# A change to a kernel

A Trainium2 kernel in raw Bass for eight cores. Each change is traced through the code before it is run; then its result is given, and at the end why.

## The inputs

From the reference program:

~~~python
D_MODEL = 1024
BATCH = 16
SEQ = 256
DEPTH = 2
DEC_BATCH = 8
DEC_SEQ = 2048
GRID_W = 64
CHUNK = 64
H_A = 4
DK_A = 128
DV_A = 128
D_A = H_A * DV_A
H_B = 4
DK_B = 128
DV_B = 128
D_B = H_B * DV_B
D_MIX = D_A + D_B
D_FF = 2816
ROPE_BASE = 10000.0
EPS = 1e-6
GATE_FLOOR = 1e-12
IN_SIZES = [H_A * DK_A, H_A * DK_A, H_A * DK_A, D_A, D_A, H_B * DK_B, H_B * DK_B, D_B, D_B]
IN_OFFSETS = [int(v) for v in np.cumsum(IN_SIZES)[:-1]]
D_IN = int(sum(IN_SIZES))
def setup_inputs(seed: int = 0) -> dict:
    key = jax.random.key(seed)
    ks = jax.random.split(key, 20)
    nrm = lambda k, shape, s: jax.random.normal(k, shape, jnp.float32) * s
    base_logit = jnp.log(2.0 ** (5.0 + jnp.arange(H_B, dtype=jnp.float32)) - 1.0)
    return {
        "x_prompt": nrm(ks[0], (BATCH, SEQ, D_MODEL), 1.0),
        "x_sample": nrm(ks[1], (DEC_BATCH, DEC_SEQ, D_MODEL), 1.0),
        "state_hgrn": nrm(ks[2], (DEC_BATCH, DEPTH, 2, H_A, DK_A, DV_A), 0.5),
        "state_ret": nrm(ks[3], (DEC_BATCH, DEPTH, 2, H_B, DK_B, DV_B), 0.5),
        "c": nrm(ks[4], (DEC_BATCH, D_MODEL), 1.0),
        "c_ctx": nrm(ks[5], (D_MODEL,), 1.0),
        "ada_w": nrm(ks[6], (DEPTH, D_MODEL, 6 * D_MODEL), 0.5 * D_MODEL ** -0.5),
        "ada_b": nrm(ks[7], (DEPTH, 6 * D_MODEL), 0.02),
        "norm_mix": 1.0 + nrm(ks[8], (DEPTH, D_MODEL), 0.05),
        "norm_ffn": 1.0 + nrm(ks[9], (DEPTH, D_MODEL), 0.05),
        "w_in": nrm(ks[10], (DEPTH, D_MODEL, D_IN), D_MODEL ** -0.5),
        "hgrn_lb_logits": nrm(ks[11], (DEPTH, 2, H_A * DK_A), 1.0),
        "hgrn_norm": 1.0 + nrm(ks[12], (DEPTH, D_A), 0.05),
        "ret_decay_logit": base_logit[None, None, :] + nrm(ks[13], (DEPTH, 2, H_B), 0.1),
        "ret_norm": 1.0 + nrm(ks[14], (DEPTH, D_B), 0.05),
        "w_out": nrm(ks[15], (DEPTH, D_MIX, D_MODEL), D_MIX ** -0.5),
        "w_up": nrm(ks[16], (DEPTH, D_MODEL, 2 * D_FF), D_MODEL ** -0.5),
        "w_down": nrm(ks[17], (DEPTH, D_FF, D_MODEL), D_FF ** -0.5),
        "norm_final": 1.0 + nrm(ks[18], (D_MODEL,), 0.05),
    }
~~~

## The kernel

This version passes the check below. Parts that the changes do not touch are left out, as marked.

~~~python
import numpy as np
from contextlib import ExitStack
import concourse.bass as bass
import concourse.mybir as mybir
from concourse.bass_utils import run_bass_kernel_spmd
F32 = mybir.dt.float32
BF16 = mybir.dt.bfloat16
AF = mybir.ActivationFunctionType
ALU = mybir.AluOpType
AX = mybir.AxisListType
NCORES = 8
L = 2
D = 1024
KC = 8
# ... lines 15 to 17 left out
TB = 512
NBLK = 5
T = TB * NBLK
SEQP = 256
SEQS = 2048
# ... lines 23 to 31 left out
P_HN = 168
P_RN = 176
P_RD = 184
NPAR = 200
C_M64 = 0
# ... lines 37 to 59 left out
ORDER1 = ((4, 3, 2, 1, 0), (0, 1, 2, 3, 4))
ORDER2 = ((0, 1, 2, 3, 4), (4, 3, 2, 1, 0))
# ... lines 62 to 64 left out
W_H = 0
W_R = 16384
W_HV = 28672
W_RV = 32768
# ... lines 69 to 71 left out
        self.engine = engine
        self.passed = {}
    def wait_ge(self, sem, value):
        if value > self.passed.get(sem.name, 0):
            self.engine.wait_ge(sem, value)
            self.passed[sem.name] = value
# ... lines 78 to 88 left out
def item(j):
    n, i = divmod(j, 5)
    return n % 2, n // 2, i
class Slot:
    def __init__(self, t):
        self.proj, self.gate, self.first, self.second, self.out = (self.at(t - k) for k in (0, 1, 2, 6, 7))
        self.copy, self.end = self.at(t - 3), self.at(t - 8)
# ... lines 96 to 102 left out
    return [(0, 16 + i) if i < 32 else (1, i - 32) for i in (2 * t, 2 * t + 1)]
def slot_groups(l, t):
    w = Slot(t)
    g = []
    if w.proj is not None:
        kind, h, i = item(w.proj)
        rope = ORDER1[l][i] > 0
        if kind == 0:
            g += [(("zf", l, w.proj), "A"), (("zb", l, w.proj), "A")]
        else:
# ... lines 113 to 129 stand in the diff
        g += [(("v0", l, w.gate), by), (("v1", l, w.gate), by)]
    if w.out is not None:
        g.append((("ss", l, w.out), "A"))
    for la, j in ada_of(l, t):
        g.append((("ada", la, j), "D"))
    return g
def layer_steps(l):
    steps = []
    for t in range(44):
        steps.append(("slot", t))
        if l == 1 and t == 0:
            steps.append(("last_norm", 0))
    steps += [("slot", 44), ("out", 0), ("slot", 45), ("norm2", 0), ("up", 0, 0, 11), ("slot", 46),
              ("up", 0, 11, NFF), ("slot", 47)]
    for i in range(NBLK):
        if i > 0:
            steps.append(("up", i, 0, NFF))
# ... lines 147 to 169 left out
    C = Counts()
# ... lines 171 to 294 left out
    kind, h, i = item(s)
    return (l * 4 + h) * 4 + len([b for b in ORDER1[l][:i] if b > 0])
def build_program():
# ... lines 298 to 318 left out
    C, FREE = count_events()
    LOADS = ring_loads()
    es = ExitStack()
    with es:
# ... lines 323 to 329 left out
        RH = sb("rh_s", [128, 30720], BF16)
        Qm = [RH[:, d * T:(d + 1) * T] for d in range(2)]
        Km = [RH[:, (2 + d) * T:(3 + d) * T] for d in range(2)]
        Vh = RH[:, 10240:15360].rearrange("p (c k) -> p c k", k=256)
        R1h = RH[:, 15360:20480].rearrange("p (c k) -> p c k", k=128)
        def rhf(off, n):
            return RH[:, off:off + 2 * n].bitcast(F32)
        SG = [rhf(20480 + d * 4096, TB) for d in range(2)]
        LN = [rhf(20480 + d * 4096 + 1024, TB) for d in range(2)]
        BB = [rhf(20480 + d * 4096 + 2048, TB) for d in range(2)]
        EP = [rhf(20480 + d * 4096 + 3072, TB) for d in range(2)]
        QSB = [rhf(28672 + 1024 * i, TB) for i in range(2)]
        tab = rhf(22528, NTAB)
        tq, tk = RH[:, 20480:20992], RH[:, 20992:21504]
        aq, ak, bq, bk = SG[1], QSB[1], LN[0], LN[1]
        ring = RH[:, 0:NRING * RSLOT].rearrange("p (s k) -> p s k", k=RSLOT)
        act = RH[:, 11264:22528].rearrange("p (j t) -> p j t", t=TB)
        RR = sb("rr_s", [128, 16896], BF16)
        qr, kr = RR[:, 0:T], RR[:, T:2 * T]
        Vr = RR[:, 5120:10240].rearrange("p (c k) -> p c k", k=256)
        R1r = RR[:, 10240:12800].rearrange("p (c k) -> p c k", k=128)
        rw = RR[:, 12800:14848].rearrange("p (t k c) -> p t k c", t=2, c=128)
        rvw = RR[:, 14848:16896].rearrange("p (k c) -> p k c", c=256)
        xbuf = [RH[:, 22528:30720].bitcast(F32).rearrange("p (k t) -> p k t", t=TB)]
        xbuf += [RR[:, 8192 * i:8192 * i + 8192].bitcast(F32).rearrange("p (k t) -> p k t", t=TB) for i in range(2)]
        hw = sb("hw_s", [128, 3, KC, 128], BF16)
        hvw = sb("hvw_s", [128, KC, 256], BF16)
        gw = [sb("gw%d_s" % k, [128, KC, 128], BF16) for k in range(2)]
        KT = {2: sb("kt2_s", [128, 4, 128], BF16), 3: sb("kt3_s", [128, 4, 128], BF16)}
        US = {2: sb("u2_s", [128, 9 * 128], F32), 3: sb("u3_s", [128, 9 * 128], F32)}
        U = {k: US[k][:, :].rearrange("p (c k) -> p c k", k=128) for k in US}
        gate = [US[2][:, 0:TB], US[2][:, TB:2 * TB]]
# ... lines 362 to 367 left out
        sqh = sb("sqh_s", [128, TB], BF16)
        rsh = sb("rsh_s", [128, TB], F32)
        sgg = sb("sgg_s", [128, TB], F32)
        och = sb("och_s", [128, TB], BF16)
        ro = sb("ro_s", [128, 4096], BF16)
        rope = [ro[:, 2048 * i:2048 * i + 2048].bitcast(F32).rearrange("p (a t) -> p a t", a=2) for i in range(2)]
        oc = ro[:, :].rearrange("p (k t) -> p k t", t=TB)
# ... lines 375 to 381 left out
        par = sb("par_s", [128, NPAR], F32)
        cst = sb("cst_s", [128, NCST], F32)
        ident = sb("ident_bf", [128, 128], BF16)
        rmat = sb("rmat_bf", [128, 128], BF16)
# ... lines 386 to 395 left out
        mA = sb("mid_s", [128, 2, 40], F32)
        eA = sb("end_s", [128, 2, 43], F32)
# ... lines 398 to 402 left out
        pO = ps("pO", [128, 512], F32)
# ... lines 404 to 418 left out
        def cs(c0, n=128):
            return cst[:, c0:c0 + n]
# ... lines 421 to 426 left out
        def rev(ap):
            return ap[:, ::-1]
        def c3(ap):
            return ap.rearrange("p (c t) -> p c t", t=64)
# ... lines 431 to 448 left out
        def epos(c):
            return c + 1 if c < 8 else c + 2
# ... lines 451 to 474 left out
        prev_o = before([k[1] for k in C.of if k[0] == "o"])
        hgrn_items = [(l, j) for l in range(L) for j in range(NITEM) if item(j)[0] == 0]
        ret_items = [(l, j) for l in range(L) for j in range(NITEM) if item(j)[0] == 1]
        prev_hgrn, prev_ret = before(hgrn_items), before(ret_items)
# ... lines 479 to 500 left out
        def tensor_program(pe):
            pw = Waiter(pe)
# ... lines 503 to 508 left out
            def wait_bank(key):
                a, d = FREE[key]
                pw.wait_ge(s["pj_act"], a)
                pw.wait_ge(s["pj_dve"], d)
                return bank(key)
            def project(w, src, key, nk=KC):
                po = wait_bank(key)
                for kc in range(nk):
                    i = pe.matmul(po[:, :], lhsT=w[:, kc, :], rhs=src[:, kc, :], start=(kc == 0), stop=(kc == nk - 1))
                i.then_inc(s["pj_full"], 1)
            def ada(l, j, w):
                po = wait_bank(("ada", l, j))
# ... lines 521 to 530 left out
            def values(l, j):
# ... lines 532 to 535 left out
                for half in range(2):
                    key = ("v%d" % half, l, j)
                    po = wait_bank(key)
# ... lines 539 to 544 left out
            def transposes(l, j, stage):
                kind, h, i = item(j)
                d, b = stage_of(l, j, stage)
                key = ("t%d" % stage, l, j)
                j1 = j if stage == 2 else s1_item(l, j)
                if kind == 0:
                    pw.wait_ge(s["Km"], C("Km", (l, j1, d)))
                else:
                    pw.wait_ge(s["kr"], C("kr", (l, j1)))
                src = Km[d] if kind == 0 else kr
                wait_bank(key)
                for c in range(4):
                    m = pe.transpose(bank16(key)[:, c, :], src[:, b * TB + c * 128:b * TB + (c + 1) * 128], ident[:, :])
                m.then_inc(s["pj_full"], 1)
            def state_sums(l, j, stage):
                kind, h, i = item(j)
                d, b = stage_of(l, j, stage)
                v = (Vh if kind == 0 else Vr)[:, b * 4:b * 4 + 4, (h % 2) * 128:(h % 2) * 128 + 128]
                pw.wait_ge(s["pj_act"], C("pj_act", ("t%d" % stage, l, j)))
                if kind == 1 and b > 0:
                    pw.wait_ge(s["pj_dve"], C("pj_dve", vkey(l, j, b, 1)))
                else:
                    pw.wait_ge(s["pj_act"], C("pj_act", vkey(l, j, b, 1)))
                if kind == 1 and b == 0:
                    v = Vp[:, :, (h % 2) * 128:(h % 2) * 128 + 128]
                if (l, j, stage) in prev_chain:
                    pw.wait_ge(s["ch"], C("ch", prev_chain[(l, j, stage)]))
                for c in range(n_chunks(kind)):
                    if kind == 0:
                        q, p0 = c // 2, 64 * (c % 2)
                        m = pe.matmul(pchunk(c), lhsT=KT[stage][p0:p0 + 64, q, :], rhs=v[p0:p0 + 64, q, :],
                                      start=True, stop=True)
                    else:
                        m = pe.matmul(pchunk(c), lhsT=KT[stage][:, c, :], rhs=v[:, c, :], start=True, stop=True)
                m.then_inc(s["p%d" % stage], 1)
            def scores(l, j):
# ... lines 581 to 583 left out
                if kind == 1:
                    pw.wait_ge(s["kr"], C("kr", (l, j1)))
                    pw.wait_ge(s["qr"], C("qr", (l, j1)))
                    po = wait_bank(("a", l, j))
# ... lines 588 to 597 left out
                for d in range(2):
                    for c in range(4):
# ... lines 600 to 605 left out
                        for g in range(2):
                            e0 = 64 * g + 32 - late
# ... lines 608 to 611 left out
            def outputs(l, j):
                kind, h, i = item(j)
                b = ORDER2[l][i]
                d1 = FIRST_DIR[l]
                v = (Vh if kind == 0 else Vr)[:, b * 4:b * 4 + 4, (h % 2) * 128:(h % 2) * 128 + 128]
                if (l, j) in prev_o:
                    pw.wait_ge(s["oc"], C("oc", prev_o[(l, j)]))
                if kind == 0:
                    pw.wait_ge(s["am"], C("am", (l, j, 1)))
                else:
                    pw.wait_ge(s["pj_dve"], C("pj_dve", ("a", l, j)))
                    pw.wait_ge(s["qd"], C("qd", (l, j, 1)))
                    pw.wait_ge(s["pj_dve"], C("pj_dve", vkey(l, j, b, 1)))
                pw.wait_ge(s["R2"], C("R2", (l, s1_item(l, j))))
                for c in range(4):
                    for d in range(2 if kind == 0 else 1):
                        pe.matmul(pO[:, c * 128:(c + 1) * 128], lhsT=v[:, c, :], rhs=Am[d][:, c, :],
                                  start=(c == 0 and d == 0), stop=False)
                n = n_chunks(kind)
                w = TB // n
                R1 = (R1h if kind == 0 else R1r)[:, b * n:(b + 1) * n, :]
                for stage, d in ((2, d1), (3, 1 - d1)):
                    if stage == 3:
                        pw.wait_ge(s["R3"], C("R3", (l, j)))
                    for c in range(n):
                        R = R1 if stage == 2 else R3
                        q = blk(Qm[d], b) if kind == 0 else Qd[d]
                        m = pe.matmul(pO[:, c * w:(c + 1) * w], lhsT=R[:, c if d == 0 else n - 1 - c, :],
                                      rhs=q[:, c * w:(c + 1) * w], start=False, stop=(stage == 3 and c == n - 1))
                m.then_inc(s["o"], 1)
            def slot(l, t):
                w = Slot(t)
                if w.proj is not None:
                    j = w.proj
                    kind, h, i = item(j)
                    b = ORDER1[l][i]
                    hb = hT[:, :, b * TB:(b + 1) * TB]
                    if t < 5:
                        pw.wait_ge(s["h"], C("h", (("n1", 0, i) if l == 0 else ("nn", 0, i), KC - 1)))
                    if kind == 0:
                        pw.wait_ge(hw_in, 16 * (l * 4 + h + 1))
                        project(hw[:, 1, :, :], hb, ("zf", l, j))
                        project(hw[:, 2, :, :], hb, ("zb", l, j))
                    else:
                        pw.wait_ge(rw_in, 16 * (l * 4 + h + 1))
                        project(rw[:, 0, :, :], hb, ("q", l, j))
# ... lines 658 to 692 stand in the diff
            pw.wait_ge(setup_dve, 11)
            pw.wait_ge(ada_first, 16)
            for j in range(16):
                ada(0, j, adf[:, j, :, :])
            for i in range(NBLK):
                for kc in range(KC):
                    square_sum(("n1", 0, i), kc)
            for l in range(L):
                for st in layer_steps(l):
                    if st[0] == "slot":
                        slot(l, st[1])
                    elif st[0] == "out":
                        i = st[1]
                        pw.wait_ge(oc_in, 16 * (l * NBLK + i + 1))
                        for f in range(KC):
                            if f % 2 == 0:
                                w = next_load()
                            project(w_tile(w, f % 2), oc, ("out", l, i, f))
# ... lines 711 to 715 left out
                    elif st[0] == "up":
                        i, j0, j1 = st[1:]
                        b = ORDER2[l][i]
                        pw.wait_ge(s["h"], C("h", (("n2", l, i), KC - 1)))
                        hb = hT[:, :, b * TB:(b + 1) * TB]
                        for j in range(j0, j1):
                            w = next_load()
                            project(w_tile(w, 0), hb, ("gate", l, i, j))
# ... lines 724 to 741 left out
        def scalar_program(ac):
# ... lines 743 to 749 left out
            def full(key):
                aw.wait_ge(s["pj_full"], C("pj_full", key))
                return bank(key)
# ... lines 753 to 795 left out
            def keys_out(l, j, stage):
                kind, h, i = item(j)
                d, b = stage_of(l, j, stage)
                key = ("t%d" % stage, l, j)
                full(key)
                if (l, j) in prev_p[stage]:
                    p = prev_p[stage][(l, j)]
                    aw.wait_ge(s["p%d" % stage], C("p%d" % stage, p))
                if stage == 2 and j == 0:
                    aw.wait_ge(s["nmm"], C("nmm", (("n1", 0, 4) if l == 0 else ("nn", 0, 4), KC - 1)))
                if kind == 1:
                    aw.wait_ge(tables, 32 * (l + 1))
                copy_out(key, KT[stage][:, :, :], bank16(key)[:, :, :],
                         None if kind == 0 else sm(O_KCOL + gcols(l, d, h)))
            def values_out(l, j):
# ... lines 811 to 815 left out
                for half in range(2):
                    dst = Vh[:, b * 4 + 2 * half:b * 4 + 2 * half + 2, :] if kind == 0 else Vp[:, 2 * half:2 * half + 2, :]
                    pv = full(("v%d" % half, l, j))
                    ac.activation(out=dst, in_=pv[:, :].rearrange("p (c k) -> p c k", k=256), func=AF.Copy).then_inc(s["pj_act"], 1)
            def stage_states(l, j, stage):
# ... lines 821 to 826 left out
                if kind == 0:
                    e = eA[:, d, 4:9:4] if d == 0 else eA[:, d, 5:0:-4]
                    aw.wait_ge(s["end"], C("end", (l, j if stage == 2 else s1_item(l, j), d)))
# ... lines 830 to 834 left out
                else:
                    mine(ac.activation(out=so[stage][:, 0, :], in_=fin[0], func=AF.Copy))
                    ac.activation(out=so[stage][:, 1, :], in_=fin[1], func=AF.Copy).then_inc(s["so%d" % stage], 1)
                after_mine()
            def slot(l, t):
                w = Slot(t)
                if w.proj is not None:
                    j = w.proj
                    kind, h, i = item(j)
                    b = ORDER1[l][i]
                    if l == 1 and t == 0:
                        aw.wait_ge(s["x_out0"], 32)
                    p = prev_hgrn.get((l, j))
                    if kind == 0:
                        for d, g in enumerate(("zf", "zb")):
                            pz = full((g, l, j))
                            if p is not None:
                                aw.wait_ge(s["k"], C("k", p + (d,)))
                            if t % 5 == 0:
                                aw.wait_ge(s["qr"], s_before("qr", l, j))
                            ac.activation(out=SG[d], in_=pz[:, :], func=AF.Sigmoid).then_inc(s["pj_act"], 1)
                    else:
                        if t % 5 == 0:
                            aw.wait_ge(s["k"], C("k", (l, j - 1, 1)))
                        elif ORDER1[l][i - 1] > 0:
                            aw.wait_ge(s["pj_full"], C("pj_full", ("rq", l, j - 1)))
                        else:
                            aw.wait_ge(s["qr"], C("qr", (l, j - 1)))
                        for g, tmp in (("q", tq), ("k", tk)):
# ... lines 864 to 869 stand in the diff
                        aw.wait_ge(s["Qm"], C("Qm", prev_hgrn[p] + (1,)))
# ... lines 871 to 880 stand in the diff
                    ac.activation(out=sgg[:, :], in_=pg[:, :], func=AF.Sigmoid).then_inc(s["pj_act"], 1)
                if w.proj is not None and kind == 0:
                    for d in range(2):
                        o_ = gcols(l, d, h)
                        aw.wait_ge(s["cl"], C("cl", (l, j, d)))
                        if p is not None:
# ... lines 887 to 892 stand in the diff
                        aw.wait_ge(s["dd"], C("dd", k + (d,)))
                        aw.wait_ge(masked, 12 * (l + 1))
                        if k in prev_hgrn:
                            aw.wait_ge(s["Qm"], C("Qm", prev_hgrn[k] + (d,)))
                        ac.activation(out=EP[d], in_=BB[d], func=AF.Exp).then_inc(s["ep"], 1)
                        aw.wait_ge(s["end"], C("end", k + (d,)))
                        aw.wait_ge(s["ep"], C("ep", k + (d,)))
                        ac.activation(out=BB[d], in_=BB[d], func=AF.Exp, scale=-1.0).then_inc(s["en"], 1)
                for stage in (2, 3):
                    jx = w.dec[stage]
# ... lines 903 to 910 stand in the diff
                        values_out(l, w.gate)
                if w.out is not None:
                    ps4 = full(("ss", l, w.out))
                    if p4 is not None:
                        aw.wait_ge(s["w"], C("w", p4))
                    ac.activation(out=rsh[:, :], in_=ps4[:, :], func=AF.Ln, bias=EPS, scale=1.0).then_inc(s["pj_act"], 1)
                    aw.wait_ge(s["pj_act"], C("pj_act", ("ss", l, w.out)))
                    ac.activation(out=rsh[:, :], in_=rsh[:, :], func=AF.Exp, scale=-0.5).then_inc(s["rs"], 1)
                for stage, jx in ((3, w.second), (2, w.first)):
                    if jx is not None and stage_of(l, jx, stage)[1] == 0:
# ... lines 921 to 923 left out
            def decay_tables(l):
                aw.wait_ge(tab_in, 16 * (l + 1))
                if l > 0:
                    aw.wait_ge(s["pj_dve"], C("pj_dve", ("a", l - 1, NITEM - 1)))
                    aw.wait_ge(s["qd"], C("qd", (l - 1, NITEM - 1, 1)))
                    aw.wait_ge(s["R3"], C("R3", (l - 1, NITEM - 1)))
                for h in range(H):
                    lf, lb = sm(O_LGAM + gcols(l, 0, h)), sm(O_LGAM + gcols(l, 1, h))
                    ac.activation(out=Dm[:, h, :], in_=tb(A_DP), func=AF.Exp, scale=lf, bias=LN_KSCALE).then_inc(tables, 1)
                    ac.activation(out=US[3][:, 512 + 128 * h:640 + 128 * h], in_=tb(A_DN), func=AF.Exp, scale=lb,
                                  bias=LN_KSCALE).then_inc(tables, 1)
                    ac.activation(out=gq[:, 0, h, :], in_=tb(A_TP1), func=AF.Exp, scale=lf).then_inc(tables, 1)
                    ac.activation(out=gq[:, 1, h, :], in_=rev(tb(A_TP1)), func=AF.Exp, scale=lb).then_inc(tables, 1)
# ... lines 937 to 943 left out
            ac.activation(out=sm(O_SC, 16), in_=par[:, P_COND:P_COND + 16], func=AF.Silu).then_inc(setup_act, 1)
            aw.wait_ge(setup_dve, 2)
            ac.activation(out=sm(O_LB + 8, 8), in_=sm(O_LB + 8, 8), func=AF.Sigmoid).then_inc(setup_act, 1)
# ... lines 947 to 959 left out
            for l in range(L):
                for st in layer_steps(l):
# ... lines 962 to 970 left out
                    elif st[0] == "up":
                        i, j0, j1 = st[1:]
                        for j in range(j0, j1):
# ... lines 974 to 977 left out
                            pg = full(("gate", l, i, j))
# ... lines 979 to 1001 left out
        def vector_program(ve):
# ... lines 1003 to 1009 left out
            def full(key):
                vw.wait_ge(s["pj_full"], C("pj_full", key))
                return bank(key)
# ... lines 1013 to 1045 left out
            def chain(l, j, stage):
# ... lines 1047 to 1090 left out
                if kind == 1 and prompt:
                    mine(ve.tensor_reduce(out=um[stage][:, :], in_=u[:, 0:4, :], axis=AX.X, op=ALU.add))
                    after_mine()
                    ve.tensor_scalar(out=um[stage][:, :], in0=um[stage][:, :], scalar1=1.0 / 128.0, scalar2=None,
                                     op0=ALU.mult).then_inc(s["um%d" % stage], 1)
            def centred_values(l, j):
# ... lines 1097 to 1104 left out
                for half in range(2):
                    key = ("v%d" % half, l, j)
                    pv = full(key).rearrange("p (c k) -> p c k", k=128)
                    if b == 0:
                        vw.wait_ge(s["pj_act"], C("pj_act", key))
                    if key in prev_v:
                        vw.wait_ge(s["pj_dve"], C("pj_dve", prev_v[key]))
# ... lines 1112 to 1114 left out
                    ve.scalar_tensor_tensor(out=dst.rearrange("p (c k) -> p c k", k=128),
                                            in0=vm[:, half, :].unsqueeze(2).to_broadcast([128, 4, 128]), scalar=-1.0 / 128.0,
                                            in1=pv, op0=ALU.mult, op1=ALU.add).then_inc(s["pj_dve"], 1)
            def decay_sums(l, j, stage):
                d, b = stage_of(l, j, stage)
                j1 = j if stage == 2 else s1_item(l, j)
                e0 = epos(8 * b)
                vw.wait_ge(s["mid"], C("mid", (l, j1, d)))
                vw.wait_ge(s["end"], C("end", (l, j1, d)))
                if d != FIRST_DIR[l]:
                    vw.wait_ge(s["end"], C("end", (l, j - j % 5 + 4, 1)))
                p = prev_hgrn.get(prev_hgrn.get((l, j)))
                if p is not None:
                    vw.wait_ge(s["ch"], C("ch", p + (stage,)))
                    vw.wait_ge(s["R%d" % stage], C("R%d" % stage, p))
                m = mA[:, d, 8 * b:8 * b + 8]
# ... lines 1131 to 1176 stand in the diff
                    b = ORDER1[l][i]
                    rope_now = kind == 1 and b > 0
                    if rope_now:
                        rn = rope_number(l, j)
                        rb = rope[rn % 2]
                        vw.wait_ge(s["rope_in%d" % (rn % 2)], 16 * C("rope_in%d" % (rn % 2), (l, j)))
                        n = kept.index((l, j))
                        if n > 0:
                            vw.wait_ge(s["qr"], n)
                        for g, dst in (("q", aq), ("k", ak)):
                            pb = full((g, l, j))
                            vw.wait_ge(s["pj_act"], C("pj_act", (g, l, j)))
                            ve.tensor_tensor(out=dst, in0=pb[:, :], in1=rb[:, 0, :], op=ALU.mult).then_inc(s["pj_dve"], 1)
                if w.proj is not None and kind == 0:
                    pq = full(("q", l, j))
                    vw.wait_ge(s["pj_act"], C("pj_act", ("q", l, j)))
                    ve.tensor_tensor(out=QSB[j % 2], in0=pq[:, :], in1=QSB[j % 2], op=ALU.mult).then_inc(s["pj_dve"], 1)
                elif w.proj is not None and rope_now:
                    for g, dst in (("rk", bk), ("rq", bq)):
                        pb = full((g, l, j))
                        ve.tensor_tensor(out=dst, in0=pb[:, :], in1=rb[:, 1, :], op=ALU.mult).then_inc(s["pj_dve"], 1)
                if w.second is not None:
                    chain(l, w.second, 3)
                if w.out is not None:
# ... lines 1201 to 1208 stand in the diff
                    o = head_outputs_before(l, jg)
                    if o is not None:
                        vw.wait_ge(s["o"], C("o", o))
                    vw.wait_ge(s["pj_dve"], C("pj_dve", ("q", l, jg)))
# ... lines 1213 to 1224 stand in the diff
                if po3 is not None:
                    vw.wait_ge(s["o"], C("o", po3))
                if kind3 == 0:
                    vw.wait_ge(s["at"], C("at", (l, j)))
                    for d in range(2):
                        ve.tensor_tensor(out=Am[d][:, :, :], in0=pA[d][:, :, :],
                                         in1=cs(C_HF if d == 0 else C_HB).unsqueeze(1).to_broadcast([128, 4, 128]),
                                         op=ALU.mult).then_inc(s["am"], 1)
                else:
                    pa = full(("a", l, j))
                    vw.wait_ge(masked, 12 * (l + 1))
                    ve.tensor_tensor(out=Am[0][:, :, :], in0=pa[:, :].rearrange("p (c t) -> p c t", t=128),
                                     in1=Dm[:, h3, :].unsqueeze(1).to_broadcast([128, 4, 128]),
                                     op=ALU.mult).then_inc(s["pj_dve"], 1)
            def residual(key, l, c, comp):
                i, f = key[2:]
                x = xbuf[x_buffer(l, i)][:, f, :]
                po = full(key)
                ve.scalar_tensor_tensor(out=x, in0=po[:, :], scalar=modcol(l, c, comp, f), in1=x, op0=ALU.mult,
                                        op1=ALU.add).then_inc(s["pj_dve"], 1)
            def decay_masks(l):
                vw.wait_ge(tables, 32 * (l + 1))
                for h in range(H):
                    t2 = US[3][:, 512 + 128 * h:640 + 128 * h]
                    ve.tensor_tensor(out=Dm[:, h, :], in0=Dm[:, h, :], in1=tb(A_TF), op=ALU.mult).then_inc(masked, 1)
                    ve.tensor_tensor(out=t2, in0=t2, in1=tb(A_TB), op=ALU.mult).then_inc(masked, 1)
                    vw.wait_ge(masked, 12 * l + 3 * h + 2)
                    ve.tensor_tensor(out=Dm[:, h, :], in0=Dm[:, h, :], in1=t2, op=ALU.add).then_inc(masked, 1)
# ... lines 1253 to 1257 left out
            ve.tensor_tensor(out=sm(O_LB + 8, 8), in0=par[:, P_LB + 8:P_LB + 16], in1=par[:, P_LB:P_LB + 8],
                             op=ALU.subtract).then_inc(setup_dve, 1)
# ... lines 1260 to 1331 left out
        def gpsimd_program(po):
# ... lines 1333 to 1338 left out
            def load_hgrn(l, h):
                src = win_d[l, :, W_H + h * 4096:W_H + h * 4096 + 3072]
                po.dma_start(out=hw[:, :, :, :], in_=src.rearrange("p (t k c) -> p t k c", t=3, c=128)).then_inc(hw_in, 16)
            def load_hgrn_values(l, m):
                src = win_d[l, :, W_HV + m * 2048:W_HV + m * 2048 + 2048]
                po.dma_start(out=hvw[:, :, :], in_=src.rearrange("p (k c) -> p k c", c=256)).then_inc(hvw_in, 16)
            def load_ret(l, h):
                src = win_d[l, :, W_R + h * 3072:W_R + h * 3072 + 2048]
                po.dma_start(out=rw, in_=src.rearrange("p (t k c) -> p t k c", t=2, c=128)).then_inc(rw_in, 16)
            def load_ret_values(l, m):
                src = win_d[l, :, W_RV + m * 2048:W_RV + m * 2048 + 2048]
                po.dma_start(out=rvw, in_=src.rearrange("p (k c) -> p k c", c=256)).then_inc(rvw_in, 16)
            def load_gate(l, kind, h):
                c0 = W_H + h * 4096 + 3072 if kind == 0 else W_R + h * 3072 + 2048
                src = win_d[l, :, c0:c0 + 1024].rearrange("p (k c) -> p k c", c=128)
                po.dma_start(out=gw[kind][:, :, :], in_=src).then_inc(gw_in[kind], 16)
            def slot_loads(l, t):
                h, r = divmod(t, 10)
                ln, hn = (l, h + 1) if h < 3 else (l + 1, 0)
# ... lines 1358 to 1393 left out
            def load_ada(l, t):
# ... lines 1395 to 1397 left out
                if t > 0:
                    gw_.wait_ge(s["pj_full"], C("pj_full", ("ada",) + ada_of(l, t - 1)[1]))
# ... lines 1400 to 1402 left out
                src = adaw_d[la, :, j:j + 2, :].rearrange("p t (k c) -> p t k c", c=128)
                po.dma_start(out=adr, in_=src).then_inc(ada_in, 16)
            def state_copies(l, j, stage):
# ... lines 1406 to 1416 left out
                else:
                    if (l, j) in prev_o:
                        gw_.wait_ge(s["o"], C("o", prev_o[(l, j)]))
                    dst = R3[:, 0:n, :]
                if kind == 0:
                    m = po.tensor_tensor(out=dst, in0=U[stage][:, 0:8, :],
                                         in1=dec(stage, j).unsqueeze(2).to_broadcast([128, 8, 128]), op=ALU.mult)
                elif b == 0:
                    gw_.wait_ge(s["um%d" % stage], C("um%d" % stage, (l, j)))
                    m = po.tensor_tensor(out=dst, in0=U[stage][:, 0:4, :],
                                         in1=um[stage][:, :].unsqueeze(2).to_broadcast([128, 4, 128]), op=ALU.subtract)
                else:
                    m = po.tensor_copy(out=dst, in_=U[stage][:, 0:4, :])
                m.then_inc(s["R%d" % stage], 1)
            def slot(l, t):
                w = Slot(t)
                slot_loads(l, t)
                if w.gate is not None and item(w.gate)[0] == 1:
                    jg = w.gate
                    b = ORDER1[l][jg % 5]
                    o = head_outputs_before(l, jg)
                    if o is not None:
                        gw_.wait_ge(s["o"], C("o", o))
                    if l == 1:
                        gw_.wait_ge(s["x_out1"], 32)
                    for g, x, y, tmp, dst in (("k", ak, bk, tk, kr), ("q", aq, bq, tq, qr)):
                        if b > 0:
                            gw_.wait_ge(s["pj_dve"], C("pj_dve", ("r" + g, l, jg)))
                            m = po.tensor_tensor(out=blk(dst, b), in0=x, in1=y, op=ALU.add)
                        else:
                            gw_.wait_ge(s["pj_act"], C("pj_act", (g, l, jg)))
                            m = po.tensor_copy(out=blk(dst, b), in_=tmp)
# ... lines 1449 to 1451 left out
                if w.proj is not None and item(w.proj)[0] == 0:
                    j = w.proj
                    h = item(j)[1]
                    for d in range(2):
                        gw_.wait_ge(s["pj_act"], C("pj_act", (("zf", "zb")[d], l, j)))
                        po.tensor_scalar(out=SG[d], in0=SG[d], scalar1=1.0, scalar2=sm(O_THR + gcols(l, d, h)), op0=ALU.min,
# ... lines 1458 to 1462 left out
                if w.gate is not None and item(w.gate)[0] == 0:
                    jg = w.gate
# ... lines 1465 to 1468 left out
                    for d in range(2):
                        gw_.wait_ge(s["k"], C("k", (l, jg, d)))
                        gw_.wait_ge(s["en"], C("en", (l, jg, d)))
                        po.tensor_tensor(out=blk(Km[d], b), in0=KK[d], in1=BB[d], op=ALU.mult).then_inc(s["Km"], 1)
                if w.proj is not None and item(w.proj)[0] == 0:
                    for d in range(2):
                        o_ = gcols(l, d, h)
                        gw_.wait_ge(s["ln"], C("ln", (l, j, d)))
# ... lines 1477 to 1518 left out
        def sync_program(sp):
            sw = Waiter(sp)
            issued = [0]
            def load():
# ... lines 1523 to 1530 left out
                if kind == "dn":
                    dst, src = slot_.rearrange("p (t k) -> p t k", k=1408), wdn_b[l, :, t0:t0 + 2, :]
                else:
                    w_b = {"out": wout_b, "up": wup_b}[kind]
                    dst = slot_[:, 0:n * 1024].rearrange("p (t k) -> p t k", k=1024)
                    src = w_b[l, :, t0:t0 + n, :]
# ... lines 1537 to 1551 left out
            def load_state(l, stage, n):
# ... lines 1553 to 1557 left out
                if c > 1:
                    lp, jp = [k[1] for k in C.of if k[0] == "s0_in%d" % stage][c - 2]
# ... lines 1560 to 1572 left out
            def load_x(l, i):
                n = x_buffer(l, i)
                if l < 0:
                    if i >= 2:
                        sw.wait_ge(s["nt"], C("nt", (("n1", 0, i - 2), KC - 1)))
                    b, src = ORDER1[0][i], xT_d
                else:
                    b, src = ORDER2[l][i], (xT_d if l == 0 else x_d)
# ... lines 1581 to 1677 left out
def _consts():
# ... lines 1679 to 1705 left out
    rope = np.zeros((128, 2, SEQS), np.float32)
    for dd in range(128):
        p = rows if dd < 64 else cols
        ang = (p * inv[dd % 32]).astype(np.float32)
        rope[dd, 0] = np.cos(ang)
        rope[dd, 1] = np.sin(ang)
# ... lines 1712 to 1722 left out
_CACHE = {}
def kernel(x_prompt, x_sample, state_hgrn, state_ret, c, c_ctx, ada_w, ada_b, norm_mix, norm_ffn, w_in,
# ... lines 1725 to 1733 left out
    cst, tabs, mats, rope = _CACHE["cst"]
# ... lines 1735 to 1745 left out
    for i in range(NCORES):
# ... lines 1747 to 1749 left out
        par = np.zeros((128, NPAR), np.float32)
# ... lines 1751 to 1792 left out
~~~

## The check

Each version is built for the chip and then run in the instruction-level simulator with its race detector on. The run must end, and the outputs must be finite and agree with the reference within bounds. A version can fail by a data race, a semaphore race, a deadlock, NaN or inf, wrong values, a read of memory that it has not written, or a refusal by the build. The simulator fills memory that was never written with NaN and refuses most reads of bytes that still belong to an earlier tile.

## Change 1, to the kernel above

~~~diff
--- before.py
+++ after.py
@@ -113,17 +113,16 @@
             g += [(("q", l, w.proj), "AD" if rope else "A"), (("k", l, w.proj), "AD" if rope else "A")]
     if w.second is not None:
         g.append((("t3", l, w.second), "A"))
-    if w.proj is not None:
-        if kind == 0:
-            g.append((("q", l, w.proj), "AD"))
-        elif rope:
-            g += [(("rk", l, w.proj), "D"), (("rq", l, w.proj), "D")]
+    if w.first is not None:
+        g.append((("t2", l, w.first), "A"))
+    if w.proj is not None and kind == 0:
+        g.append((("q", l, w.proj), "AD"))
     if w.out is not None:
         g.append((("g", l, w.out), "AD"))
+    if w.proj is not None and kind == 1 and rope:
+        g += [(("rk", l, w.proj), "D"), (("rq", l, w.proj), "D")]
     if w.second is not None and item(w.second)[0] == 1:
         g.append((("a", l, w.second), "D"))
-    if w.first is not None:
-        g.append((("t2", l, w.first), "A"))
     if w.gate is not None and item(w.gate)[1] % 2 == 0:
         kind, h, i = item(w.gate)
         by = "A" if kind == 0 else "D" if ORDER1[l][i] > 0 else "AD"
@@ -658,35 +657,33 @@
                         project(rw[:, 1, :, :], hb, ("k", l, j))
                 if w.second is not None:
                     transposes(l, w.second, 3)
-                if w.proj is not None:
-                    if kind == 0:
-                        project(hw[:, 0, :, :], hb, ("q", l, j))
-                if w.out is not None:
-                    outputs(l, w.out)
-                if w.proj is not None and kind == 1 and b > 0:
-                    for g, src in (("k", tk), ("q", tq)):
-                            pw.wait_ge(s["pj_act"], C("pj_act", (g, l, j)))
-                            po = wait_bank(("r" + g, l, j))
-                            pe.matmul(po[:, :], lhsT=rmat[:, :], rhs=src, start=True, stop=True).then_inc(s["pj_full"], 1)
-                if w.second is not None:
-                    state_sums(l, w.second, 3)
+                if w.first is not None:
+                    transposes(l, w.first, 2)
+                if w.proj is not None and kind == 0:
+                    project(hw[:, 0, :, :], hb, ("q", l, j))
                 if w.out is not None:
                     k4, h4, i4 = item(w.out)
                     b4 = ORDER2[l][i4]
                     pw.wait_ge(gw_in[k4], 16 * (l * 4 + h4 + 1))
                     project(gw[k4], hT[:, :, b4 * TB:(b4 + 1) * TB], ("g", l, w.out))
+                    outputs(l, w.out)
+                if w.proj is not None and kind == 1 and b > 0:
+                    for g, src in (("k", tk), ("q", tq)):
+                        pw.wait_ge(s["pj_act"], C("pj_act", (g, l, j)))
+                        po = wait_bank(("r" + g, l, j))
+                        pe.matmul(po[:, :], lhsT=rmat[:, :], rhs=src, start=True, stop=True).then_inc(s["pj_full"], 1)
+                if w.second is not None:
+                    state_sums(l, w.second, 3)
+                if w.first is not None:
+                    state_sums(l, w.first, 2)
                 if w.second is not None:
                     scores(l, w.second)
-                if w.first is not None:
-                    transposes(l, w.first, 2)
                 if w.gate is not None and item(w.gate)[1] % 2 == 0:
                     values(l, w.gate)
                 if w.out is not None:
                     pw.wait_ge(s["sqh"], C("sqh", (l, w.out)))
                     po = wait_bank(("ss", l, w.out))
                     pe.matmul(po[:, :], lhsT=ones128[:, :], rhs=sqh[:, :], start=True, stop=True).then_inc(s["pj_full"], 1)
-                if w.first is not None:
-                    state_sums(l, w.first, 2)
                 for n, (la, ja) in enumerate(ada_of(l, t)):
                     pw.wait_ge(ada_in, 16 * (t + 1))
                     ada(la, ja, adr[:, n, :, :])
@@ -864,6 +861,8 @@
                             copy_out((g, l, j), tmp)
                 if w.second is not None:
                     keys_out(l, w.second, 3)
+                if w.first is not None:
+                    keys_out(l, w.first, 2)
                 if w.proj is not None and kind == 0:
                     pq = full(("q", l, j))
                     if prev_hgrn.get(p) is not None:
@@ -871,10 +870,6 @@
                     ac.activation(out=QSB[j % 2], in_=pq[:, :], func=AF.Sigmoid).then_inc(s["pj_act"], 1)
                 if w.out is not None:
                     p4 = prev_o.get((l, w.out))
-                    aw.wait_ge(s["o"], C("o", (l, w.out)))
-                    if p4 is not None:
-                        aw.wait_ge(s["pj_full"], C("pj_full", ("ss",) + p4))
-                    ac.activation(out=sqh[:, :], in_=pO[:, :], func=AF.Square).then_inc(s["sqh"], 1)
                     pg = full(("g", l, w.out))
                     if p4 is not None:
                         aw.wait_ge(s["oc"], C("oc", p4))
@@ -887,6 +882,11 @@
                             aw.wait_ge(s["scan"], C("scan", p + (d,)))
                         ac.activation(out=LN[d], in_=SG[d], func=AF.Ln, scale=sm(O_OML + o_),
                                       bias=sm(O_LB + o_)).then_inc(s["ln"], 1)
+                if w.out is not None:
+                    aw.wait_ge(s["o"], C("o", (l, w.out)))
+                    if p4 is not None:
+                        aw.wait_ge(s["pj_full"], C("pj_full", ("ss",) + p4))
+                    ac.activation(out=sqh[:, :], in_=pO[:, :], func=AF.Square).then_inc(s["sqh"], 1)
                 if w.gate is not None and item(w.gate)[0] == 0:
                     k = (l, w.gate)
                     for d in range(2):
@@ -903,8 +903,6 @@
                     if jx is not None and item(jx)[0] == 0:
                         aw.wait_ge(s["ga%d" % stage], C("ga%d" % stage, (l, jx)))
                         ac.activation(out=dec(stage, jx), in_=dec(stage, jx), func=AF.Exp).then_inc(s["gx%d" % stage], 1)
-                if w.first is not None:
-                    keys_out(l, w.first, 2)
                 if w.gate is not None:
                     kv, hv, iv = item(w.gate)
                     if hv % 2 == 0 and (kv == 0 or ORDER1[l][iv] == 0):
@@ -1131,46 +1129,42 @@
                 e = eA[:, d, e0 - 1:e0 + 7] if d == 0 else eA[:, d, e0 + 1:e0 + 9]
                 ve.tensor_tensor(out=dec(stage, j), in0=m if d == 0 else rev(m), in1=e if d == 0 else rev(e),
                                  op=ALU.add).then_inc(s["ga%d" % stage], 1)
-            def gates(l, j):
+            def gates(l, j, d):
                 kind, h, i = item(j)
                 b = ORDER1[l][i]
-                for d in range(2):
-                    lnf, bb = (LN[d], BB[d]) if d == 0 else (rev(LN[d]), rev(BB[d]))
-                    k = (l, j, d)
-                    vw.wait_ge(s["ln"], C("ln", k))
-                    if (l, j) in prev_hgrn:
-                        vw.wait_ge(s["Km"], C("Km", prev_hgrn[(l, j)] + (d,)))
-                    ve.tensor_tensor_scan(out=bb, data0=cs(C_M64, 512), data1=lnf, initial=0.0, op0=ALU.mult,
-                                          op1=ALU.add).then_inc(s["scan"], 1)
-                    vw.wait_ge(s["scan"], C("scan", k))
-                    m = mA[:, d, 8 * b:8 * b + 8]
-                    ve.tensor_copy(out=m, in_=c3(BB[d])[:, :, 31 + d]).then_inc(s["mid"], 1)
-                    vw.wait_ge(s["mid"], C("mid", k))
-                    ve.tensor_tensor(out=c3(BB[d]), in0=c3(BB[d]), in1=m.unsqueeze(2).to_broadcast([128, 8, 64]),
-                                     op=ALU.subtract).then_inc(s["dd"], 1)
-                    vw.wait_ge(s["dd"], C("dd", k))
-                    e0 = epos(8 * b)
-                    lp, np_ = (l, j // 5 - 2) if j >= 10 else (l - 1, 6)
-                    if b == 0 and lp >= 0:
-                        vw.wait_ge(s["so2"], C("so2", (lp, 5 * np_ + ORDER1[lp].index(0))))
-                        vw.wait_ge(s["so3"], C("so3", (lp, 5 * np_ + ORDER2[lp].index(0))))
-                    ve.tensor_copy(out=eA[:, d, e0:e0 + 8], in_=c3(BB[d])[:, :, 63 - 63 * d]).then_inc(s["end"], 1)
+                lnf, bb = (LN[d], BB[d]) if d == 0 else (rev(LN[d]), rev(BB[d]))
+                k = (l, j, d)
+                vw.wait_ge(s["ln"], C("ln", k))
+                if (l, j) in prev_hgrn:
+                    vw.wait_ge(s["Km"], C("Km", prev_hgrn[(l, j)] + (d,)))
+                ve.tensor_tensor_scan(out=bb, data0=cs(C_M64, 512), data1=lnf, initial=0.0, op0=ALU.mult,
+                                      op1=ALU.add).then_inc(s["scan"], 1)
+                vw.wait_ge(s["scan"], C("scan", k))
+                m = mA[:, d, 8 * b:8 * b + 8]
+                ve.tensor_copy(out=m, in_=c3(BB[d])[:, :, 31 + d]).then_inc(s["mid"], 1)
+                vw.wait_ge(s["mid"], C("mid", k))
+                ve.tensor_tensor(out=c3(BB[d]), in0=c3(BB[d]), in1=m.unsqueeze(2).to_broadcast([128, 8, 64]),
+                                 op=ALU.subtract).then_inc(s["dd"], 1)
+                vw.wait_ge(s["dd"], C("dd", k))
+                e0 = epos(8 * b)
+                lp, np_ = (l, j // 5 - 2) if j >= 10 else (l - 1, 6)
+                if b == 0 and lp >= 0:
+                    vw.wait_ge(s["so2"], C("so2", (lp, 5 * np_ + ORDER1[lp].index(0))))
+                    vw.wait_ge(s["so3"], C("so3", (lp, 5 * np_ + ORDER2[lp].index(0))))
+                ve.tensor_copy(out=eA[:, d, e0:e0 + 8], in_=c3(BB[d])[:, :, 63 - 63 * d]).then_inc(s["end"], 1)
             def slot(l, t):
                 w = Slot(t)
-                if w.gate is not None and item(w.gate)[0] == 0:
-                    gates(l, w.gate)
+                hgrn_gate = w.gate is not None and item(w.gate)[0] == 0
+                if hgrn_gate:
+                    gates(l, w.gate, 0)
+                if w.end is not None:
+                    end(l, w.end)
+                if hgrn_gate:
+                    gates(l, w.gate, 1)
                 for stage in (2, 3):
                     jx = w.dec[stage]
                     if jx is not None and item(jx)[0] == 0:
                         decay_sums(l, jx, stage)
-                if w.end is not None:
-                    ke, he, ie = item(w.end)
-                    if (l, w.end) in prev_o:
-                        vw.wait_ge(s["oc_out"], 16 * C("oc_out", prev_o[(l, w.end)]))
-                    vw.wait_ge(s["w"], C("w", (l, w.end)))
-                    g0 = (P_HN if ke == 0 else P_RN) + l * 4 + he
-                    ve.scalar_tensor_tensor(out=och[:, :], in0=pO[:, :], scalar=par[:, g0:g0 + 1], in1=sgg[:, :],
-                                            op0=ALU.mult, op1=ALU.mult).then_inc(s["oc"], 1)
                 if w.proj is not None:
                     j = w.proj
                     kind, h, i = item(j)
@@ -1201,8 +1195,8 @@
                     pg = full(("g", l, w.out))
                     vw.wait_ge(s["pj_act"], C("pj_act", ("g", l, w.out)))
                     ve.tensor_tensor(out=sgg[:, :], in0=pg[:, :], in1=sgg[:, :], op=ALU.mult).then_inc(s["pj_dve"], 1)
-                if w.second is not None:
-                    masks(l, w.second)
+                if w.first is not None:
+                    chain(l, w.first, 2)
                 if w.gate is not None and item(w.gate)[0] == 0:
                     jg = w.gate
                     bg = ORDER1[l][jg % 5]
@@ -1213,12 +1207,20 @@
                     for d in range(2):
                         vw.wait_ge(s["ep"], C("ep", (l, jg, d)))
                         ve.tensor_tensor(out=blk(Qm[d], bg), in0=QSB[jg % 2], in1=EP[d], op=ALU.mult).then_inc(s["Qm"], 1)
+                if w.second is not None:
+                    masks(l, w.second)
                 if w.gate is not None and item(w.gate)[0] == 1 and item(w.gate)[1] % 2 == 0:
                     centred_values(l, w.gate)
-                if w.first is not None:
-                    chain(l, w.first, 2)
                 for la, ja in ada_of(l, t):
                     ada(la, ja)
+            def end(l, j):
+                ke, he, ie = item(j)
+                if (l, j) in prev_o:
+                    vw.wait_ge(s["oc_out"], 16 * C("oc_out", prev_o[(l, j)]))
+                vw.wait_ge(s["w"], C("w", (l, j)))
+                g0 = (P_HN if ke == 0 else P_RN) + l * 4 + he
+                ve.scalar_tensor_tensor(out=och[:, :], in0=pO[:, :], scalar=par[:, g0:g0 + 1], in1=sgg[:, :],
+                                    op0=ALU.mult, op1=ALU.mult).then_inc(s["oc"], 1)
             def masks(l, j):
                 kind3, h3, i3 = item(j)
                 po3 = prev_o.get((l, j))
~~~

### Trace

1. The hunks, in the diff's order.
- `slot_groups`: `t2` moves up behind `t3`, the HGRN `q` stands alone, and `rk`, `rq` move from before `g` to behind it. This touches the numbering of the projection banks and of `pj_full`, `pj_act`, `pj_dve`.
- `tensor_program.slot`: transposes 3 and 2 are adjacent, `g` is projected before `outputs`, `rk`/`rq` follow, then state sums 3 and 2, scores, values, `ss`.
- Scalar: `keys_out(first, 2)` moves up. The `sqh` Square (with its waits on `o` and on the earlier `ss`) moves behind the `LN` loop.
- Vector: `gates` takes one `d`. `end(l, w.end)` runs between the two directions. `chain(first, 2)` comes before the `Qm` products, and `masks` after them.

2. PE order against the list. The new list is: `zf,zb` or `q,k`; `t3`; `t2`; HGRN `q`; `g`; `rk,rq`; `a`; `v0,v1`; `ss`; `ada`. The PE issues its banked groups in exactly this order. `outputs` and `state_sums` take no banked key. The `pj_full` numbering therefore agrees.

3. Scalar order against the list. Entries whose mark contains A are `zf,zb` or `q,k`, `t3`, `t2`, HGRN `q`, `g`, `v` and `ss`. The engine issues the Sigmoids or copies, `keys_out` 3, `keys_out` 2, the `q` Sigmoid, the `g` Sigmoid, `values_out`, and the `ss` Ln. `sqh` increments its own semaphore, so moving it changes no `pj_act` number. This agrees.

4. Vector order against the list: does `pj_dve` still follow it? Entries with D are rope `q,k`, HGRN `q`, `g`, `rk,rq`, `a`, `v`, `ada`. The vector slot first issues the `aq`/`ak` products. Its next branch is `elif w.proj is not None and rope_now: for g, dst in (("rk", bk), ("rq", bq))`. Then come `chain(l, w.second, 3)` and, only after it, `ve.tensor_tensor(out=sgg[:, :], in0=pg[:, :], ...).then_inc(s["pj_dve"], 1)`. So the engine's order is `rk, rq, g`, while the list now has `g, rk, rq`. The old list had `rk, rq, g`, matching this same vector code. No hunk moves the `g` product ahead of `rk`.

5. Does such a slot occur? Take layer 0, t = 7. `proj` is 7, and `item(7)` gives n = 1, i = 2, kind 1. `ORDER1[0][2]` is 2, so rope is on. `out` is t − 7 = 0, so `g` exists. `second` is 1 and `first` is 5. `gate` is 6, with kind 1, h = 0 and block 3, which adds `v0, v1` with mark D. The list reads `q, k, t3, t2, g, rk, rq, v0, v1, ss`, then ada keys if any.

6. The numbers. Let `pj_dve` be N after the rope `q,k` products. Counting along the list, `C("pj_dve", g)` = N+1, `rk` = N+2, `rq` = N+3. The actual increments are N+1 from the `rk` product, N+2 from `rq`, and N+3 from the `g` product. `count_events` is left out. The list's D marks, its exact match with the old engine order on both scalar and vector, and `a, d = FREE[key]` point to its numbers coming from this list.

7. Who relies on the number for `g`? `wait_bank` does, for the next key on that bank, through `pw.wait_ge(s["pj_dve"], d)`. The tile declarations for the projection banks are left out. Of the eight 2 KiB banks, `pO` takes one. The two `pA` score buffers appear to take one each, and 8 chunks of 128 fp32 columns for the state sums take two more, leaving about three. With three, `g`, `rk`, `rq` use three different banks and `v0` takes the bank of `g`. With four it is `v1`. Either falls in the same slot.

8. Following the PE and DVE at t = 7 with three banks: the `v0` matmul may start once the scalar Sigmoid of `g` is counted and `pj_dve` ≥ N+1. The value N+1 is reached when the `rk` product completes. At that time DVE still has `rq`, chain 3 and then the read `in0=pg[:, :]`. Does something else hold the PE back? Ahead of `values` it runs state sums 3 and 2 and the scores. State sums 2 can wait on `ch` of chain 3, but that lies before the `g` product on DVE. No printed wait for this slot's chain 2 binds the PE ahead of `values`. Nothing printed makes the PE wait for the `g` product.

9. So a TensorE write into `g`'s bank and a VectorE read of it are unordered. The Trainium skill's PSUM page states that a TensorE write meeting a VectorE access in one bank × quadrant raises `PSUM_COLLISION`. Even without overlap in time, the read may see `v0`'s values.

10. Might it deadlock first? GpSimd waits for `rq` at N+3, met only after the `g` product. That product needs `pj_full` and `pj_act` for `g`. The scalar `g` Sigmoid needs `oc` of the earlier output, from `end`, which comes earlier in the DVE slot. `end` needs `w`, belonging to the previous slot's output. None of these waits directly on this slot's `qr`. No cycle appears, and N+2 for `rk` is late rather than early.

11. Remaining moves. `end` between the gate directions: `gates(…, 1)` needs `ln`, issued by the scalar engine a slot earlier, so `end` cannot block it in a ring. `keys_out(first, 2)` writes `KT[2]`, guarded by `aw.wait_ge(s["p%d" % stage], ...)`. `sqh` keeps both its waits in the new place. `chain(first, 2)` follows `p2`, which the PE issues before scores, and `masks` needs only `at` or `a` from scores; both lie ahead of `values`, so this order is feasible.

12. Late `masks`: `Am` is overwritten only after `vw.wait_ge(s["o"], C("o", po3))`, and that wait moved with it.

13. Weighing: the reversed `g` against `rk, rq` numbering lets a bank be refilled one release too early, on every rope slot that also has an output. It is an ordering gap visible to a race detector whatever the timing. Wrong values would only follow it. The remaining uncertainty is the unseen counting code. The forecast is a data race on the projection bank of `g`.

Verdict before the run: it fails with a data race (chance of passing: 12 in 100).

### Result

The version failed with a data race.

~~~text
PsumBankConflict: PSUM bank conflict (core 0): PE WRITE(pj0) and the earlier DVE READ(pj0) both use PSUM bank 0, partitions 0-31, and nothing orders them: the earlier instruction is DVE instruction #247 and engine PE is only synchronized with DVE instructions through #246.
Prior Instruction I-22670 : DVE TensorTensor out=[dt.float32@sgg_s_set:[[512, 128], [1, 512]]] in=[dt.float32@pj0_set:[[512, 128], [1, 512]], dt.float32@sgg_s_set:[[512, 128], [1, 512]]] op=AluOpType.mult  update:S[s_pj_dve]++1
Current Instruction I-1026 :  PE Matmult out=[dt.float32@pj0_set:[[512, 128], [1, 256]]] in=[dt.bfloat16@rr_s_set+14848:[[16896, 128], [1, 256]], dt.bfloat16@hT_s_set+1536:[[20480, 128], [1, 128]]] start_tensor_calc=True stop_tensor_calc=False tile_size=(128, 128) tile_position=(0, 0) 
~~~

## Trying a fix

Steps 4 to 8 found this. DVE #247 is the `sgg` product reading `pj0`; the PE write, `rr_s` at 14848 and `hT_s` at 1536, is item 6's `v0`. Synchronization through #246 misses that read. The product must precede `rk`, `rq`; placed before chain 3, its bank release cannot wait on `p3`.

~~~diff
--- before.py
+++ after.py
@@ -1186,5 +1186,9 @@
                     vw.wait_ge(s["pj_act"], C("pj_act", ("q", l, j)))
                     ve.tensor_tensor(out=QSB[j % 2], in0=pq[:, :], in1=QSB[j % 2], op=ALU.mult).then_inc(s["pj_dve"], 1)
-                elif w.proj is not None and rope_now:
+                if w.out is not None:
+                    pg = full(("g", l, w.out))
+                    vw.wait_ge(s["pj_act"], C("pj_act", ("g", l, w.out)))
+                    ve.tensor_tensor(out=sgg[:, :], in0=pg[:, :], in1=sgg[:, :], op=ALU.mult).then_inc(s["pj_dve"], 1)
+                if w.proj is not None and rope_now:
                     for g, dst in (("rk", bk), ("rq", bq)):
                         pb = full((g, l, j))
@@ -1192,8 +1196,4 @@
                 if w.second is not None:
                     chain(l, w.second, 3)
-                if w.out is not None:
-                    pg = full(("g", l, w.out))
-                    vw.wait_ge(s["pj_act"], C("pj_act", ("g", l, w.out)))
-                    ve.tensor_tensor(out=sgg[:, :], in0=pg[:, :], in1=sgg[:, :], op=ALU.mult).then_inc(s["pj_dve"], 1)
                 if w.first is not None:
                     chain(l, w.first, 2)
~~~

The Vector order becomes HGRN `q`, `g`, `rk`, `rq`, `a`, `v`, as the list has it, so each bank release counts its own read. The new risk is a ring, since chain 3 now follows a wait for the `g` Sigmoid. That Sigmoid needs the `g` projection, and `oc` from `end`, both ahead of chain 3's input. A second fault in the left-out chain or scores code remains possible. Chance of passing: 85 in 100.

The patched version deadlocked.

~~~text
DeadlockException: Deadlock detected!
simulate(): machine quiescent with 5 timeline(s) still parked — deadlock:
  Core 0: PE waits for DVE, DVE waits for PL, PL waits for PE.
  Core 0: PE is stuck at I-2139 (EventSemaphore, just before kernel.py:556): s_pj_dve (Sem131) is 102 and must be >= 103. DVE I-23288 (TensorTensor, kernel.py:1183) would add 1, but comes 3 instructions after I-23285, where DVE is stuck; 701 more instructions would add to it.
  Core 0: DVE is stuck at I-23285 (EventSemaphore, just before kernel.py:1183): s_qr (Sem134) is 5 and must be >= 6. PL I-29401 (TensorTensor, kernel.py:1447) would add 1, but comes 4 instructions after I-29397, where PL is stuck; 34 more instructions would add to it.
[cut]
~~~

### A second try, on top of the first

The release race is gone; a second fault of the change, hidden by it, shows. PE is in `wait_bank` of `transposes`, short of `pj_dve` 103. Counting D marks: 16 setup ada keys, then 86 in slots 0 to 15, make 102, so 103 is item 16's rope `q`. With three banks `t2` takes that bank. The `q` product waits for `qr` 6, item 15's. GpSimd likely holds it for `o` of item 9, the earlier head's output of block 4 (`head_outputs_before` is left out). That output belongs to slot 16, behind `t2`. Moving `t2` ahead of `outputs` closed the ring. This repair issues `outputs` before `t2` in rope slots. `outputs` takes no banked key, so no count moves; in layer 1 the same slot rings through the scalar copy's `qr` wait and is covered too.

~~~diff
--- before.py
+++ after.py
@@ -658,4 +658,7 @@
                 if w.second is not None:
                     transposes(l, w.second, 3)
+                early = w.out is not None and w.proj is not None and kind == 1 and b > 0
+                if early:
+                    outputs(l, w.out)
                 if w.first is not None:
                     transposes(l, w.first, 2)
@@ -667,5 +670,6 @@
                     pw.wait_ge(gw_in[k4], 16 * (l * 4 + h4 + 1))
                     project(gw[k4], hT[:, :, b4 * TB:(b4 + 1) * TB], ("g", l, w.out))
-                    outputs(l, w.out)
+                    if not early:
+                        outputs(l, w.out)
                 if w.proj is not None and kind == 1 and b > 0:
                     for g, src in (("k", tk), ("q", tq)):
~~~

In rope slots `outputs` needs only results of the slot before and `oc` from `end`, which stands ahead of the rope products, so `o`, `qr` and the `q` release follow in turn. HGRN slots keep the change's order; there `t2` reuses the bank of `zf`, which does not need this slot's `o`. The remaining risk is another ring or race in left-out waits, notably around the hoisted chain 2. Chance of passing: 82 in 100.

The patched version passed the check.

The last run bears out both repairs together: the `sgg` product ahead of `rk`, `rq`, and `outputs` ahead of `t2` in rope slots; the patched version was not run on a chip. Both faults are cured. That `o` of item 9 held GpSimd was a guess at the left-out `head_outputs_before`. The message supports it: the instruction that adds to `qr` comes four after the one where GpSimd is stuck waiting for the PE, which is the distance from the `o` wait in the printed code. The pass supports it too. The layer 1 ring was never seen alone. The forecast's "only results of the slot before" is false: `outputs` also waits for `R2`, which at a head's first output is made in the same slot, and for centred values of earlier slots. Given up are `t2` before `outputs` and `g` before `outputs` in every rope slot with an output, though the ring needs only those whose gate waits for that slot's `o`.

## Why change 1 failed

Two rules decide the case. A bank's release is a count taken from `slot_groups`, so each engine must issue its counted reads in that list's order. Before the change the list ran `rk, rq, g`, matching the vector order, and that protected the bank.

The second rule concerns order within one engine. The PE stops at `wait_bank`, so nothing that the bank's release depends on may stand behind that wait. `t2` takes the bank of rope `q` three keys earlier. Its release runs through `qr` and, at the second retention head, through this slot's `outputs`. The old order put `transposes(l, w.first, 2)` after `outputs` and so was free of the ring.

Both rules come from the code and the messages. That the counts follow `slot_groups` is inferred, since `count_events` is left out; the 102 counted from the list's D marks fits it. A chip could be harmed by the first fault too: the Trainium skill's PSUM page says that a TensorE write and a VectorE read at once in one bank × quadrant collide, with wrong data. Not run on a chip.

The trace in hindsight. The forecast was right for the first fault. Step 4 decided it, and steps 6 to 8 carried it to `v0` overwriting the bank. Step 13 is false where it says "one release too early": the bank's wait asks N+1 and the `g` read makes N+3, so it passes two increments early. Step 7's guess of three banks is settled by the `hT` offset, which marks `v0`, three keys after `g`. Step 8's doubt is settled as well: the PE is held, but one instruction short of the read.

Step 10's "No cycle appears" missed the second fault. It looked for a ring around the `g` product and not at `t2`, whose bank wait now stood before `outputs`. Slot 16 shows it, while the race at t = 7 comes first and hid it. Step 11 examined `keys_out(first, 2)` and its guard, but not the bank that the moved transposes take.

To carry over. When a shared list numbers the releases of rotating PSUM banks and a change reorders it, compare it with the issue order of every engine that increments those counters, products left unmoved included. Then, for each group moved earlier, follow the release of the bank it takes back to its sources, and check that none of them stands behind that group on the same engine.
